# A change to a kernel

A Trainium2 kernel in Tile. Each change is traced through the code before it is run; then its result is given, and at the end why.

## The inputs

From the reference program:

~~~python
D_MODEL = 1024
BATCH = 1
SEQ = 2048
DEPTH = 1
HEAD_DIM = D_MODEL // 16
ATTN_HEADS = 6
ATTN_WIDTH = ATTN_HEADS * HEAD_DIM
ATTN_PATTERNS = ((128, 1), (512, 4), (2048, 16))
HEADS_PER_PATTERN = ATTN_HEADS // len(ATTN_PATTERNS)
CONV_GROUPS = 4
CONV_WIDTH = CONV_GROUPS * HEAD_DIM
CONV_TAPS = 31
LRU_HEADS = 6
LRU_WIDTH = LRU_HEADS * HEAD_DIM
LRU_CONV_TAPS = 4
LRU_C = 8.0
MIX_WIDTH = ATTN_WIDTH + CONV_WIDTH + LRU_WIDTH
D_FF = 4 * D_MODEL
RMS_EPS = 1e-6
LN_EPS = 1e-5
Q0 = 0
K0 = Q0 + ATTN_WIDTH
V0 = K0 + ATTN_WIDTH
CA0 = V0 + ATTN_WIDTH
CG0 = CA0 + CONV_WIDTH
LG0 = CG0 + CONV_WIDTH
LX0 = LG0 + LRU_WIDTH
IN_COLS = LX0 + LRU_WIDTH
kernel_name = "hymba_style_conv_dilattn_rglru_block"
_drawn_inputs = setup_inputs
def setup_inputs(seed: int = 0) -> dict:
    key = jax.random.key(seed)
    ks = jax.random.split(key, 20)
    n = jax.random.normal
    f32 = jnp.float32
    x = n(ks[0], (BATCH, SEQ, D_MODEL), f32)
    norm1_g = 1.0 + 0.02 * n(ks[1], (DEPTH, D_MODEL), f32)
    w_in = n(ks[2], (DEPTH, D_MODEL, IN_COLS), f32) * D_MODEL ** -0.5
    conv_dw_w = n(ks[3], (DEPTH, CONV_TAPS, CONV_WIDTH), f32) * CONV_TAPS ** -0.5
    conv_dw_b = 0.02 * n(ks[4], (DEPTH, CONV_WIDTH), f32)
    conv_ln_g = 1.0 + 0.02 * n(ks[5], (DEPTH, CONV_WIDTH), f32)
    conv_ln_b = 0.02 * n(ks[6], (DEPTH, CONV_WIDTH), f32)
    lru_conv_w = n(ks[7], (DEPTH, LRU_CONV_TAPS, LRU_WIDTH), f32) * LRU_CONV_TAPS ** -0.5
    lru_conv_b = 0.02 * n(ks[8], (DEPTH, LRU_WIDTH), f32)
    blk = LRU_WIDTH // LRU_HEADS
    lru_wa = n(ks[9], (DEPTH, LRU_HEADS, blk, blk), f32) * blk ** -0.5
    lru_ba = 0.02 * n(ks[10], (DEPTH, LRU_WIDTH), f32)
    lru_wx = n(ks[11], (DEPTH, LRU_HEADS, blk, blk), f32) * blk ** -0.5
    lru_bx = 0.02 * n(ks[12], (DEPTH, LRU_WIDTH), f32)
    a_c = jax.random.uniform(ks[13], (DEPTH, LRU_WIDTH), f32, 0.9, 0.999)
    a0 = a_c ** (1.0 / LRU_C)
    lru_lambda = jnp.log(a0) - jnp.log1p(-a0)
    w_out = n(ks[14], (DEPTH, MIX_WIDTH, D_MODEL), f32) * MIX_WIDTH ** -0.5
    norm2_g = 1.0 + 0.02 * n(ks[15], (DEPTH, D_MODEL), f32)
    w_up = n(ks[16], (DEPTH, D_MODEL, D_FF), f32) * D_MODEL ** -0.5
    w_down = n(ks[17], (DEPTH, D_FF, D_MODEL), f32) * D_FF ** -0.5
    final_g = 1.0 + 0.02 * n(ks[18], (D_MODEL,), f32)
    return {"x": x, "norm1_g": norm1_g, "w_in": w_in, "conv_dw_w": conv_dw_w, "conv_dw_b": conv_dw_b,
            "conv_ln_g": conv_ln_g, "conv_ln_b": conv_ln_b, "lru_conv_w": lru_conv_w, "lru_conv_b": lru_conv_b,
            "lru_wa": lru_wa, "lru_ba": lru_ba, "lru_wx": lru_wx, "lru_bx": lru_bx, "lru_lambda": lru_lambda,
            "w_out": w_out, "norm2_g": norm2_g, "w_up": w_up, "w_down": w_down, "final_g": final_g}
def setup_inputs(seed=0):
    import zlib
    import numpy as np
    out = dict(_drawn_inputs(seed))
    spreads = {}
    factors = {'norm1_g': 5.126,
     'conv_dw_b': 31.836,
     'conv_ln_g': 59.464,
     'conv_ln_b': 64.0,
     'lru_ba': 21.866,
     'lru_bx': 43.41,
     'norm2_g': 10.456,
     'final_g': 25.334,
     'lru_conv_b': 5.156}
    for name, (base, spread) in spreads.items():
        noise = np.random.default_rng([zlib.crc32(name.encode()), seed]).standard_normal(out[name].shape)
        drawn = base * np.exp(spread * noise) if base else spread * noise
        out[name] = __import__('jax').numpy.asarray(drawn.astype(out[name].dtype))
    for name, factor in factors.items():
        out[name] = (out[name] * factor).astype(out[name].dtype)
    return out
~~~

## The kernel

This version passes the check below. Parts that the changes do not touch are left out, as marked.

~~~python
import numpy as np
import concourse.bass as bass
import concourse.tile as tile
from concourse import mybir
F32 = mybir.dt.float32
F32R = mybir.dt.float32r
AF = mybir.ActivationFunctionType
OP = mybir.AluOpType
PSUM = bass.MemoryType.PSUM
P = 128
D = 1024
S = 2048
HS = 1024
NB = 512
KT = D // P
F = 4096
HD = 64
# ... lines 18 to 20 left out
NSET = FT // 2
# ... lines 22 to 29 left out
Q_T, K_T, V_T, CA_T, CG_T, LG_T, LX_T = 0, 3, 6, 9, 11, 13, 16
MIX_ORDER = [3, 4, 5, 6, 7, 0, 1, 2]
COLUMN_ORDER = ([11, 9, 12, 10, 0, 3, -1, 1, 4, 2, 5, 16, 13, 17, 14, 18, 15],
                [11, 9, 12, 10, 0, 3, 1, 4, 2, 5, 16, 13, 17, -1, 14, 18, 15])
VW = 3 * P
A11, A12, A22, S1, S2, S3, S4, A21 = range(8)
IN_SHARE, OUT_SHARE, UP_SHARE, DOWN_SHARE = 1.15, 0.7, 1.0, 1.0
# ... lines 37 to 70 left out
def body(tc, xt, w_in, w_v, w_out, w_up, w_down, vecs, lru_wa, lru_wx, consts, g_row, out, out_rows):
# ... lines 72 to 94 left out
    def X(i):
        return rounded[i // 4][:, i % 4 * HS:(i % 4 + 1) * HS]
    def ring(tiles):
        at = [0]
# ... lines 99 to 102 left out
    slot = ring([X(i) for i in range(24)])
    wide_ring = ring([X(24 + i // 2)[:, i % 2 * NB:(i % 2 + 1) * NB] for i in range(8)])
    tmp_tile = ring([fp.tile([P, NB], F32, name=f"tmp{i}") for i in range(3)])
    raw_tile = ring([fp.tile([P, NB], F32, name=f"raw{i}") for i in range(5)])
    row_tile = ring([fp.tile([P, HS], F32, name=f"row{i}") for i in range(2)])
    def z_tile():
        return zp.tile([P, HS], F32, name="z", tag="Z")
    def wide_tile():
        return wp.tile([P, HS + 32], F32, name="wide", tag="W")
    def work(h):
        return wide_tile() if h == 0 else mtile()
    def mtile():
        return mp.tile([P, 544], F32, name="m", tag="M")
# ... lines 116 to 121 left out
    def main_bank():
        taken[0] += 1
        return pm.tile([P, NB], F32, name="mm", tag="mm")
    def mix_bank():
        return px.tile([P, NB], F32, name="mb", tag="mb")
    def conv_bank():
        return pc.tile([P, NB], F32, name="cb", tag="cb")
    def low():
        return tc.high_priority(offset=LOW)
    def first():
        return tc.high_priority()
    zscr = tc.dram_tile([6, P, S], F32, name="zscr")
    vscr = tc.dram_tile([S, VW], F32, name="vscr")
# ... lines 135 to 139 left out
    rscr = tc.dram_tile([S], F32, name="rscr")
# ... lines 141 to 148 left out
    out_w = tc.dram_tile([KT, P, HS], F32, name="out_w")
    cscr = tc.dram_tile([P, HS], F32, name="cscr")
    down_w = tc.dram_tile([2 * KT, P, NB], F32, name="down_w")
    ident = cst.tile([P, P], F32, name="ident")
# ... lines 153 to 162 left out
    rcol = [cst.tile([P, HS // P], F32, name=f"rcol{h}") for h in range(2)]
# ... lines 164 to 168 left out
    def v(name, i=0, n=1):
        at = VEC[name][0] + i
        return vec[:, at:at + n]
    def setup():
        for m, w in enumerate((lru_wa, lru_wx)):
            raw = wide_tile()[:, :3 * P]
            nc.gpsimd.memset(raw, 0.0)
            for t in range(3):
                for j in range(2):
                    nc.sync.dma_start(raw[j * HD:(j + 1) * HD, t * P + j * HD:t * P + (j + 1) * HD], w[2 * t + j])
            gh, gl = X(22)[:, m * 3 * P:(m + 1) * 3 * P], X(23)[:, m * 3 * P:(m + 1) * 3 * P]
            split(raw, gh, gl)
            for part, a in ((m, gh), (2 + m, gl)):
                nc.sync.dma_start(gates_w.rearrange("t p n -> p t n")[:, :, part * P:(part + 1) * P],
                                  a.bitcast(F32).rearrange("p (t n) -> p t n", t=3))
        zero = cst.tile([P, 32], F32, name="zero")
        nc.gpsimd.memset(zero, 0.0)
        for t in range(2):
            nc.sync.dma_start(uscr[t][:, 0:32], zero)
        for t in range(3):
            nc.sync.dma_start(lscr[t][:, 0:32], zero)
        lam = v("lru_lambda", 0, 3)
        w = [splus[:, 3 * i:3 * i + 3] for i in range(5)]
        nc.scalar.activation(w[0], lam, AF.Abs)
        nc.scalar.activation(w[0], w[0], AF.Exp, scale=-1.0)
        nc.vector.tensor_scalar(w[1], w[0], 2.0, None, op0=OP.add)
        nc.vector.reciprocal(w[1], w[1])
        nc.vector.tensor_tensor(w[0], w[0], w[1], OP.mult)
        nc.vector.tensor_tensor(w[1], w[0], w[0], OP.mult)
        nc.vector.memset(w[2], 1.0 / 19)
        for n in range(17, 0, -2):
            nc.vector.tensor_tensor(w[2], w[2], w[1], OP.mult)
            nc.vector.tensor_scalar(w[2], w[2], 1.0 / n, None, op0=OP.add)
        nc.vector.scalar_tensor_tensor(w[2], w[2], 2.0, w[0], op0=OP.mult, op1=OP.mult)
        nc.vector.tensor_scalar(w[3], lam, -1.0, 0.0, op0=OP.mult, op1=OP.max)
        nc.vector.tensor_add(w[2], w[2], w[3])
        nc.vector.tensor_scalar(w[3], w[2], 8.0, None, op0=OP.mult)
        nc.vector.tensor_scalar(w[4], w[2], -8.0, None, op0=OP.mult)
    def split(raw, h, l, scale=None):
        if scale is None:
            nc.scalar.copy(h, raw)
            nc.vector.tensor_sub(l, raw, h.bitcast(F32))
        else:
            nc.scalar.activation(h, raw, AF.Copy, scale=scale)
            nc.vector.scalar_tensor_tensor(l, raw, scale, h.bitcast(F32), op0=OP.mult, op1=OP.subtract)
    def load_w(src):
        n = src.shape[-1]
        raw = raw_tile()[:, :n]
        nc.sync.dma_start(raw, src)
        h, l = wide_ring()[:, :n], wide_ring()[:, :n]
        split(raw, h, l)
        return h, l
    def products(banks, w, n, a, first_, last_):
        wh, wl = w
        ah, al = a
        sl = slice(n * P, (n + 1) * P)
        for b, bank in enumerate(banks):
            cols = slice(b * NB, (b + 1) * NB)
            nc.tensor.matmul(bank, wh[:, sl], ah[:, cols], start=first_, stop=False)
        for b, bank in enumerate(banks):
            cols = slice(b * NB, (b + 1) * NB)
            nc.tensor.matmul(bank, wh[:, sl], al[:, cols], start=False, stop=False)
        for b, bank in enumerate(banks):
            cols = slice(b * NB, (b + 1) * NB)
            nc.tensor.matmul(bank, wl[:, sl], ah[:, cols], start=False, stop=last_)
    def sum_squares(sq, k, blk, src):
        cols = slice(blk * NB, (blk + 1) * NB)
        if k == 0:
            nc.scalar.activation(sq[:, cols], src, AF.Square)
        else:
            t = tmp_tile()
            nc.scalar.activation(t, src, AF.Square)
            nc.vector.tensor_add(sq[:, cols], sq[:, cols], t)
    def total(bank, ones, pair):
        h, l = pair
        with first():
            nc.tensor.matmul(bank, ones, h, start=True, stop=False)
            nc.tensor.matmul(bank, ones, l, start=False, stop=True)
    def quarter_mean(bank, pair):
        nc.tensor.matmul(bank, ones_cr, pair[0], start=True, stop=False)
        nc.tensor.matmul(bank, ones_cr, pair[1], start=False, stop=True)
    def groups(tiles, first_pair, last_pair):
        out_, i = [], 0
        n = len(tiles)
        if first_pair:
            out_.append(tiles[:3])
            i = 3
        stop = n - 2 if last_pair else n
        while i < stop:
            out_.append(tiles[i:i + 1])
            i += 1
# ... lines 260 to 328 stand in the diff
                zc = z[:, cols]
                if t < CA_T:
                    g = t % 3
                    src = bank
                    if g == 1:
                        zc = zc.rearrange("p (r s) -> p s r", r=4)
                        src = bank.rearrange("p (s r) -> p s r", r=4)
                        r = r.rearrange("p (s r) -> p s r", r=4)
                    elif g == 2:
# ... lines 338 to 356 stand in the diff
                gates[t - CG_T] = z
            elif t < LX_T:
                nc.scalar.activation(z, z, AF.Gelu_apprx_tanh)
# ... lines 360 to 408 stand in the diff
        return nc.gpsimd
    def until(h, *tiles):
        while not all((h, t) in ready for t in tiles):
            yield 0
    def landing(h):
        for _ in range(2 if h else 4):
            yield 0
    def conv_taps(t0, n, early, tiles=(0, 1)):
        tile_, q = wide_tile if early else mtile, nc.sync if early else nc.gpsimd
        us, ys = [], []
        for t in tiles:
            us.append(tile_())
            q.dma_start(us[-1][:, :n + 30], uscr[t][:, t0 + 2:t0 + n + 32])
            ys.append(tile_()[:, :n])
        yield from landing(0 if early else 1)
        for k in range(TAPS):
            for t, u, a in zip(tiles, us, ys):
                w = v("conv_dw_w", t * TAPS + k)
                if k == 0:
                    nc.vector.tensor_scalar(a, u[:, 0:n], w, v("conv_dw_b", t), op0=OP.mult, op1=OP.add)
                else:
                    nc.vector.scalar_tensor_tensor(a, u[:, k:k + n], w, a, op0=OP.mult, op1=OP.add)
# ... lines 431 to 435 left out
    def conv_norm(t0, yc, early):
        tile_, q = wide_tile if early else mtile, nc.gpsimd
        s = tile_()[:, :NB]
        nc.vector.tensor_add(s, yc[0], yc[1])
        pair = work_pair(0 if early else 1)
        split(s, *pair)
        yield 1.4
        yield 0
        bank = conv_bank()
        total(bank, ones_cr, pair)
# ... lines 446 to 449 left out
        nc.scalar.activation(s, yc[0], AF.Square)
        nc.scalar.activation(q0, yc[1], AF.Square)
        yield 1.4
        nc.vector.tensor_add(q0, q0, s)
        pair = work_pair(0 if early else 1)
        split(q0, *pair)
        yield 1.4
        yield 0
        bank = conv_bank()
        total(bank, ones_cr, pair)
        yield 0
        nc.scalar.activation(s, bank, AF.Sqrt, bias=eps_l)
# ... lines 462 to 486 left out
    def lru_mixer(h):
        n = HS if h == 0 else NB
        for t0 in range(h * HS, (h + 1) * HS, n):
            for t in range(3):
# ... lines 491 to 503 left out
                for c in range(0, n, NB):
# ... lines 505 to 508 left out
                    for m, (dst, name) in enumerate(((r, "lru_ba"), (i, "lru_bx"))):
                        bank = mix_bank() if h and m else conv_bank()
                        wh, wl = (gw[:, part * P:(part + 1) * P] for part in (m, 2 + m))
# ... lines 512 to 539 left out
    def fetch_keys(h, g, bt, half):
        load = attn_loads(h).dma_start
        c0 = h * HS + bt * NB + half * 256
        back = (P, NB, HS)[g]
        own = slice(c0, c0 + 256)
        lead = 0 if c0 < back else P if g == 0 else 256
        width = lead + 256
        raw = mtile()[:, :NB]
        for a in range(2):
            ap = slice(a * HD, (a + 1) * HD)
            load(raw[ap, :].rearrange("p (j n) -> p j n", j=2), zscr[Q_T + g][:, own].rearrange("(j p) n -> p j n", j=2))
        lows = []
        for j in range(2 if lead else 1):
            kl = mtile_r()[:, :width if lead else NB]
            lows.append(kl)
            rows = slice(j * HD, (j + 1) * HD)
            for a in range(2):
                dst = kl[a * HD:(a + 1) * HD, :].bitcast(F32)
                if g == 0 and lead:
                    load(dst, zscr[K_T + g][rows, c0 - lead:c0 + 256])
                elif lead:
                    at = c0 // back * back
                    src = zscr[K_T + g][rows, at - back:at + back].rearrange("p (b n) -> p b n", b=2)
                    load(dst.rearrange("p (b n) -> p b n", b=2), src[:, :, c0 - at:c0 - at + 256])
                else:
                    load(dst.rearrange("p (j n) -> p j n", j=2), zscr[K_T + g][:, own].rearrange("(j p) n -> p j n", j=2))
        vv = mtile()[:, :width]
        vc = slice(g * P, (g + 1) * P)
        if g == 0:
            load(vv.rearrange("p (b c) -> p b c", c=P), vscr[c0 - lead:c0 + 256, vc].rearrange("(b p) c -> p b c", p=P))
        else:
            for at, t in ((lead, 0),) + (((0, back),) if lead else ()):
                dst = vv[:, at:at + 256].rearrange("p (u c) -> p u c", u=2)
                if g == 1:
                    base = h * HS + bt * NB - t
                    src = vscr[base:base + NB, vc].rearrange("(s r) c -> s r c", r=4)
                    load(dst, src[:, 2 * half:2 * half + 2, :])
                else:
                    base = h * HS - t
                    src = vscr[base:base + HS, vc].rearrange("(s r e) c -> s r e c", r=8, e=2)
                    at_r = bt * 4 + half * 2
                    for e in range(2):
                        load(dst[e * HD:(e + 1) * HD], src[:, at_r:at_r + 2, e, :])
        return raw, lows, vv, lead
    def split_keys(raw, lows, vv, lead):
        qs = mtile_r()
        nc.scalar.copy(qs, raw)
        nc.vector.tensor_sub(qs[HD:, :], raw[HD:, :], qs[HD:, :].bitcast(F32))
        keys = []
        for kl in lows:
            kh = mtile_r()[:, :kl.shape[-1]]
            nc.scalar.copy(kh, kl.bitcast(F32))
            nc.vector.tensor_sub(kl, kl.bitcast(F32), kh.bitcast(F32))
            keys += [(kh, kl)] if lead else [(kh[:, j * 256:(j + 1) * 256], kl[:, j * 256:(j + 1) * 256]) for j in range(2)]
        return qs, keys, vv, lead
# ... lines 595 to 601 stand in the diff
        sets = [(g, bt, half) for g in range(3) for bt in range(2) for half in range(2)]
        t0 = h * HS
        def bias_of(g):
            b = mtile()[:, :NB]
            attn_loads(h).dma_start(b, consts[:, g * NB:(g + 1) * NB])
            return b
        bias = bias_of(0)
        got = fetch_keys(h, *sets[0])
        yield from landing(h)
        qs, keys, vv, lead = split_keys(*got)
        yield 1.8
        ob, outs, turn, done = None, None, None, []
        turned = []
        def batch_end(g, bt, ob):
            nonlocal outs
            if g < 2:
                o = mtile()[:, :NB]
                if g == 0:
                    copies = [lambda: nc.scalar.copy(o, ob)]
                else:
                    copies = [lambda: nc.scalar.copy(o.rearrange("p (s r) -> p r s", r=4), ob.rearrange("p (r s) -> p r s", r=4))]
                saves = [lambda: stores(h).dma_start(oscr[g][:, t0 + bt * NB:t0 + (bt + 1) * NB], o)]
            else:
                if bt == 0:
                    outs = [mtile()[:, :NB] for _ in range(2)]
                oo = ob.rearrange("p (r s) -> p r s", r=8)
                copies = [lambda b=b, o=outs[b]: nc.scalar.copy(
# ... lines 629 to 631 left out
            if bt == 1:
                saves.append(lambda: store_stats(h, g))
            done.extend((copies, saves))
        def run_done():
            if done:
                for f in done.pop(0):
                    f()
        def values():
            nonlocal ob
            if turned[0][2] == 0:
                ob = mix_bank()
            for g, bt, u, prev, before, own, p, vv in reversed(turned):
                sl = slice(u * P, (u + 1) * P)
                for at in ((0, before), (P, own)):
                    if at[0] or prev:
                        for j in range(2):
                            hp = slice(j * HD, (j + 1) * HD)
                            c = slice(at[1] + j * HD, at[1] + (j + 1) * HD)
                            q = slice(j * 256 + at[0], j * 256 + at[0] + P)
# ... lines 651 to 656 left out
        for n, (g, bt, half) in enumerate(sets):
            for uu in range(2):
# ... lines 659 to 664 left out
                unit = g * 8 + bt * 4 + u
# ... lines 666 to 671 left out
                for j in range(2):
# ... lines 673 to 680 left out
                    src = sc if prev else sc[:, have:have + P]
# ... lines 682 to 699 left out
                def turn(g=g, bt=bt, u=u, prev=prev, before=before, own=own, sb=sb, vv=vv):
# ... lines 701 to 711 left out
                if uu and n + 1 < len(sets):
                    qs, keys, vv, lead = split_keys(*got)
# ... lines 714 to 734 left out
    def combine(h):
# ... lines 736 to 769 left out
        held = []
# ... lines 771 to 774 left out
        for b, g in parts:
            c = slice(t0 + b * NB, t0 + (b + 1) * NB)
            w = mtile()[:, :NB]
            for j in range(2):
                loads(h).dma_start(w[j * HD:(j + 1) * HD, :], wscr[g][j:j + 1, c].to_broadcast([HD, NB]))
            o = mtile()[:, :NB]
            loads(h).dma_start(o, oscr[g][:, c])
            held.append((c, g, w, o))
            yield 0
            yield 0
            if len(held) == 3:
# ... lines 786 to 788 left out
        while held:
# ... lines 790 to 792 left out
    def mixers(h):
        if h:
            yield from attention(h)
            yield from combine(h)
            yield from conv_rest(HS)
            yield from lru_mixer(h)
        else:
            yield from until(0, -1, Q_T, K_T)
            yield from attention(0)
            yield from until(0, "conv", *range(LG_T, LX_T + 3))
            yield from lru_mixer(0)
            yield from combine(0)
    def convolutions():
        yield from conv_whole(0, HS, True)
        ready.add((0, "conv"))
        yield from until(1, CA_T, CG_T)
        yield from conv_ahead(HS)
    aside, filler, chores, credit = [None], [None], [], [0.0]
    def chore():
        if chores and next(chores[0], chores) is chores:
            chores.pop(0)
    mains, seen = {}, [0]
    held_engines = (mybir.EngineType.PE, mybir.EngineType.DVE, mybir.EngineType.Activation)
    def step(gen):
        if gen[0] is None:
            return 0
        traced = nc.cur_bb.bb.instructions
        for i in traced[seen[0]:]:
            mains[i.engine] = i
# ... lines 822 to 828 stand in the diff
        if cost is None:
            gen[0] = None
        return cost or 0
    def tick(share):
        chore()
        credit[0] = min(credit[0] + share, 2.0 * share)
        if credit[0] <= 0:
            return
        cost = step(aside)
        credit[0] -= cost or step(filler)
    def hi(i):
        return X(i)[:, :NB]
    def lo(i):
        return X(i)[:, NB:]
    def f32(a):
        return a.bitcast(F32)
    def halves(raw, h, l):
        nc.scalar.copy(h, raw)
        nc.vector.tensor_sub(l, raw, f32(h))
# ... lines 848 to 858 left out
    def act_split(m, n):
        i = ACTS[m] + n
        halves(f32(lo(i)), hi(i), lo(i))
    def out_pair(w, pairs):
        if w in (2, 3):
            return X(20 + 2 * w), X(21 + 2 * w)
        i = w % 4 * 2
        return pairs[i:i + 2]
    def out_load(w, pairs):
        nc.sync.dma_start(f32(out_pair(w, pairs)[1]), out_w[CHANNELS[w]])
    def out_split(w, pairs):
        wh, wl = out_pair(w, pairs)
        halves(f32(wl), wh, wl)
    def out_matmuls(n, pairs, banks, ks):
        m, w = out_at(n)
        wh, wl = out_pair(w, pairs)
        bank = banks[n % 4]
        b0 = ACTS[m]
        for k in ks:
            sl = slice(k * P, (k + 1) * P)
            nc.tensor.matmul(bank, wh[:, sl], hi(b0 + k), start=k == 0, stop=False)
            nc.tensor.matmul(bank, wh[:, sl], lo(b0 + k), start=False, stop=False)
            nc.tensor.matmul(bank, wl[:, sl], hi(b0 + k), start=False, stop=k == KT - 1)
    def out_first(pairs):
        out_load(0, pairs)
# ... lines 884 to 894 stand in the diff
            out_load(3, pairs)
        for n0, n1 in ((0, 2), (2, 4), (4, 5), (5, 8)):
            act_load(h, 0, n0, n1)
    def low_tiles(h):
        lp = pool(f"low{h}", 1, side="right", reuse_waits="tile")
        wraw = lp.tile([P, 4 * NB], F32, name="wraw")
        more = [lp.tile([P, HS], F32R, name=f"pair{5 + i}") for i in range(3)]
        plain = lp.tile([P, 3 * NB], F32, name="low")
        rest = [lp.tile([P, NB], F32, name=f"low{i}") for i in range(13)]
        at = [wraw[:, i * NB:(i + 1) * NB] for i in range(4)] + [plain[:, i * NB:(i + 1) * NB] for i in range(3)] + rest
        return wraw, plain, at, more
    class Weights:
        def __init__(self, wraw, plain, at, pairs):
            self.wraw, self.plain, self.at, self.pairs = wraw, plain, at, pairs
        def load(self, f):
            at = self.at
            nc.sync.dma_start(at[2], w_up[f][:, 2 * NB:3 * NB])
            nc.sync.dma_start(at[0], w_up[f][:, 0:NB])
            nc.sync.dma_start(at[4 + f % 2 * 2], w_up[f][:, NB:2 * NB])
# ... lines 914 to 918 left out
        def first(self):
            halves(self.wraw[:, :HS], self.pairs[0], self.pairs[1])
# ... lines 921 to 930 left out
        def of(self, i, f):
            if i == 4:
                return self.pairs[6][:, :NB], self.pairs[6][:, NB:]
            n, c = {1: (0, 0), 6: (0, 1), 7: (2, 0), 5: (2, 1)}.get(i, (4, (i + f + 1) % 2))
            return [self.pairs[n + j][:, c * NB:(c + 1) * NB] for j in range(2)]
    def sp_order():
        queued, mark = [], [len(nc.cur_bb.bb.instructions)]
        def in_order():
            for i in nc.cur_bb.bb.instructions[mark[0]:]:
                if i.engine == mybir.EngineType.SP:
                    if queued:
                        tc.add_manual_dep(i, queued[-1].name, mybir.DependencyInfo(
# ... lines 943 to 946 left out
    def outproj(h, wts, banks, begun):
        at, pairs = wts.at, wts.pairs
        e_at = [mtile()[:, :NB] for _ in range(4)] if h else at[16:19]
        es = len(e_at)
        sq, sqt = (at[12], at[14]), at[19]
# ... lines 952 to 957 left out
        def residual(n):
            m, d, tok = where(n)
            nc.sync.dma_start(e_at[n % es], xt[d][:, tok])
        def evac(n):
            m, d, tok = where(n)
            k, e = d % 4, e_at[n % es]
            t = tiles[k]
            g = t[{(1, 0): A21, (1, 1): A22, (0, 0): A11, (0, 1): A12}[m, d // 4]]
            nc.scalar.activation(g, e, AF.Copy, scale=v("norm2_g", d))
            nc.sync.dma_start(xscr[d][:, tok], e)
            if d == 0:
                nc.scalar.activation(sq[m], e, AF.Square)
            else:
                nc.scalar.activation(sqt, e, AF.Square)
                nc.vector.tensor_add(sq[m], sq[m], sqt)
            if g is t[A22]:
                nc.sync.dma_start(ascr[k], g)
                nc.vector.tensor_add(t[S1], t[A21], g)
                if k < 2:
                    split_op(S1, k, t[S1])
            elif g is t[A11]:
                split_op(A11, k, g)
                nc.vector.tensor_sub(t[A21], g, t[A21])
                split_op(S3, k, t[A21])
                nc.vector.tensor_sub(g, t[A22], t[A21])
                split_op(S2, k, g)
            elif g is t[A12]:
                nc.vector.tensor_sub(t[A11], g, t[A11])
                if k < 2:
                    split_op(A12, k, g)
                    split_op(S4, k, t[A11])
        if not begun:
            out_second(h, pairs)
        in_order = sp_order()
# ... lines 992 to 1029 left out
    def up(h, wts, banks, rest, prologue):
        sq, tiles = rest
        at = wts.at
# ... lines 1033 to 1035 left out
        def product(i, f, bank, fresh):
            wh, wl = wts.of(i, f)
# ... lines 1038 to 1066 left out
        for f in range(NSET + 1):
            last = f == NSET - 1
# ... lines 1069 to 1117 left out
            elif not f:
                means = [(mtile_r(), mtile_r()) for m in range(2)]
# ... lines 1120 to 1166 left out
    def down_steps(h):
# ... lines 1168 to 1181 left out
        def t_load(t):
            n, kp = divmod(t, 8)
            i = PRODUCTS[n]
            def block(dst, a, b):
                rows = slice(16 * a + 2 * kp, 16 * a + 2 * kp + 2)
# ... lines 1187 to 1233 left out
    def down(h, steps, banks, hooks):
# ... lines 1235 to 1238 left out
        rp = pool(f"late{h}", 1, side="right", reuse_waits="tile")
        z0, z1 = (rp.tile([P, 4 * NB], F32, name=f"z{i}") for i in range(2))
        mrow = rp.tile([P, HS], F32, name="mrow")
        sq = {m: rp.tile([P, NB], F32, name=f"sum{m}") for m in (1, 0)}
# ... lines 1243 to 1250 left out
        def tok(m):
# ... lines 1252 to 1268 left out
        def finish(m, zs, load=None):
# ... lines 1270 to 1278 left out
            pair = mtile_r(), mtile_r()
# ... lines 1280 to 1302 left out
        def turn(bank, z, c):
# ... lines 1304 to 1369 left out
        def evac(i, j):
            if i == 1:
                nc.scalar.copy(part(u, j), banks[j])
            elif i == 7:
                nc.scalar.copy(part(vv, j), banks[j])
            elif i == 6:
                nc.vector.tensor_add(part(u, j), part(u, j), banks[j])
            else:
                z = {2: z0, 4: z1, 5: z0, 3: vv}[i]
                nc.vector.tensor_add(part(z, j), part(z, j), banks[j])
                if h and i == 5:
                    nc.vector.tensor_add(part(vv, j), part(vv, j), banks[j])
# ... lines 1382 to 1409 left out
        in_order = sp_order()
        for g in range(56):
            n, kp = divmod(g, 8)
# ... lines 1413 to 1416 left out
            if n == 6:
                hooks(kp)
            for x in range(8):
                j, kk = divmod(x, 2) if edge else (x % 4, x // 4)
# ... lines 1421 to 1425 left out
                elif kp == 7 and kk:
                    with first():
                        evac(i, j)
                if x in (3, 7) and (kp, x) not in ((7, 7), (0, 3)):
                    tick(DOWN_SHARE)
            if kp == 7:
                if i == 6:
                    nc.vector.tensor_add(vv, vv, u)
                elif i == 2:
                    chores.append(squares(0, z0, True))
                    nc.scalar.dma_start(yscr[:, :, tok(0)].rearrange("j p n -> p j n"), three(z0))
                elif i == 4:
                    chores.append(squares(1, z1, True))
                elif i == 5:
                    chores.append(finish(1, (z1, z0)))
            in_order()
        if h:
            return iter(())
        def again():
            nc.gpsimd.dma_start(three(z1), yscr[:, :, tok(0)].rearrange("j p n -> p j n"))
        return finish(0, (z1, vv), again)
# ... lines 1447 to 1477 stand in the diff
    seen[0] = len(nc.cur_bb.bb.instructions)
    main = pool("banks", 1, PSUM, reuse_waits="tile")
    banks = [main.tile([P, NB], F32, name=f"bank{i}") for i in range(4)]
    banks = banks[taken[0] % 4:] + banks[:taken[0] % 4]
    begun = 0
    for h in range(2):
        wraw, plain, at, more = low_tiles(h)
        pairs = pairs + more
        wts = Weights(wraw, plain, at, pairs)
        rest = outproj(h, wts, banks, begun)
        steps = down_steps(h)
# ... lines 1489 to 1491 left out
        def hooks(kp):
            if kp == 0:
                while aside[0] is not None:
                    tick(1e9)
            elif h == 0 and kp == 1:
                close("early0")
                nb = pool("xb1", 1, reuse_waits="tile")
                rounded[6] = nb.tile([P, 4 * HS], F32R, name="rounded7")
                state_["pairs"] = left_pairs(1)
            elif h == 0 and kp == 2:
                out_load(0, state_["pairs"])
            elif h == 0:
                for n0, n1 in ((), ((0, 2),), ((2, 4),), ((4, 5), (5, 6)), ((6, 8),), ())[kp - 2]:
                    act_load(1, 1, n0, n1)
                if kp in (3, 5, 6):
                    out_load({3: 1, 5: 2, 6: 3}[kp], state_["pairs"])
                if kp > 3:
                    act_split(1, 2 * kp - 8)
                    act_split(1, 2 * kp - 7)
                if kp == 5:
                    out_split(0, state_["pairs"])
        tail = down(h, steps, banks, hooks)
        close(f"second{h}")
        if h:
            while chores:
# ... lines 1517 to 1519 left out
        else:
            pairs = state_["pairs"]
            out_matmuls(0, pairs, banks, range(KT))
            out_second(1, pairs)
            while chores:
                chore()
            for _ in range(4):
# ... lines 1527 to 1570 left out
~~~

## The check

Each version is built for the chip and then run in the instruction-level simulator with its race detector on. The run must end, and the outputs must be finite and agree with the reference within bounds. A version can fail by a data race, a semaphore race, a deadlock, NaN or inf, wrong values, a read of memory that it has not written, or a refusal by the build. The simulator fills memory that was never written with NaN and refuses most reads of bytes that still belong to an earlier tile. Tile gives a tile its slot at its first write; tiles of one tag take their slots in the order in which the code first writes them, while other ready work may be reordered; a deadlock over slots is found when the kernel is built.

## Change 1, to the kernel above

~~~diff
--- before.py
+++ after.py
@@ -260,69 +260,114 @@
         if last_pair:
             out_.append(tiles[stop:])
         return out_
-    def project(src, group, acts, nk, evac, hook=None):
-        banks = [[main_bank() if i < 2 else mix_bank() for _ in range(2)] for i in range(len(group))]
-        w = {}
-        if not len(acts):
-            acts.between = lambda: w.update({0: load_w(src(group[0], 0))})
-        for k in range(nk):
-            while len(acts) < k + 1:
-                acts.more()
-            if hook is not None and k == hook[0]:
-                hook[1]()
-            for i, t in enumerate(group):
-                if k % 4 == 0 and (k or i not in w):
-                    w[i] = load_w(src(t, k // 4))
-                products(banks[i], w[i], k % 4, acts[k], k == 0, k == nk - 1)
-                tick(IN_SHARE)
-            while len(acts) < (min(k + 2, nk) if k < 4 else nk):
-                acts.more()
-        for i, t in enumerate(group):
-            evac(t, banks[i])
     last_x = [None]
     ready = set()
-    def inproj(h, after):
-        sq = row_tile()
-        class Acts(list):
-            between = None
-            def more(self):
-                k = len(self)
-                hh, ll = slot(), slot()
-                for blk in range(2):
+    in_order = [False]
+    def in_projections(hooks):
+        slots, units, begin = [], [], []
+        for h in range(2):
+            begin.append(len(slots))
+            for grp in groups(COLUMN_ORDER[h], h == 0, True):
+                for c0 in (0, 4) if grp[0] < 0 else (0,):
+                    now = {}
+                    for k in range(KT):
+                        for t in grp:
+                            if t < 0 or k % 4 == 0:
+                                q = slice(k // 4 * NB, (k // 4 + 1) * NB)
+                                src = w_v[k] if t < 0 else w_in[t if t < V_T else t - 3][:, q]
+                                units.append(dict(src=src, first=len(slots), lead=2 if t < 0 else 4))
+                                now[t] = units[-1]
+                            now[t]["last"] = len(slots)
+                            slots.append((h, grp, c0, k, t, now[t]))
+        turn = begin[1]
+        todo, at = [], 0
+        for n, u in enumerate(units):
+            at = max(at, u["first"] - u["lead"], units[n - 4]["last"] + 1 if n >= 4 else 0)
+            assert at <= u["first"]
+            def load(u=u):
+                raw = raw_tile()[:, :u["src"].shape[-1]]
+                nc.sync.dma_start(raw, u["src"])
+                return raw
+            def consume(raw, u=u):
+                n = raw.shape[-1]
+                u["pair"] = wide_ring()[:, :n], wide_ring()[:, :n]
+                split(raw, *u["pair"])
+            todo.append([at, len(todo), at - u["lead"] - 2, load, consume])
+        sq, r1 = row_tile(), row_tile()
+        acts = [[(slot(), slot()) for _ in range(KT)] for h in range(2)]
+        xw = [wide_tile() for _ in range(KT)]
+        def x_load(k):
+            for c in (slice(0, NB), slice(NB, HS)) if k == 0 else (slice(0, HS),):
+                last_x[0] = nc.sync.dma_start(xw[k][:, c], xt[k][:, c])
+                if k == 0 and c.start == 0:
+                    pump(0, 1)
+        def x_whole(k):
+            hh, ll = acts[0][k]
+            x = xw[k][:, :HS]
+            for c in (slice(0, NB), slice(NB, HS)) if k == 0 else (slice(0, HS),):
+                split(x[:, c], hh[:, c], ll[:, c], v("norm1_g", k))
+                if k == 0 and c.start == 0:
+                    consume_next()
+            if k == 0:
+                nc.scalar.activation(sq, x, AF.Square)
+            else:
+                nc.scalar.activation(x, x, AF.Square)
+                nc.vector.tensor_add(sq, sq, x)
+        for k in range(KT):
+            for blk in range(2):
+                i = 2 * k + blk
+                at = turn + (4 * i - 40 if k < 4 else 2 * i - 24 if k < 6 else (0, 2, 3, 5)[i - 12])
+                def load(k=k, blk=blk):
+                    raw = raw_tile()
+                    nc.sync.dma_start(raw, xt[k][:, HS + blk * NB:HS + (blk + 1) * NB])
+                    return raw
+                def consume(raw, k=k, blk=blk):
                     cols = slice(blk * NB, (blk + 1) * NB)
-                    raw = raw_tile()
-                    dma = nc.sync.dma_start(raw, xt[k][:, h * HS + blk * NB:h * HS + (blk + 1) * NB])
-                    if h == 0:
-                        last_x[0] = dma
+                    hh, ll = acts[1][k]
                     split(raw, hh[:, cols], ll[:, cols], v("norm1_g", k))
-                    with tc.high_priority(offset=-20 if h == 0 and k == 0 else 0):
-                        sum_squares(sq, k, blk, raw)
-                    if self.between is not None:
-                        self.between()
-                        self.between = None
-                self.append((hh, ll))
-        acts = Acts()
-        if h:
-            while len(acts) < KT:
-                acts.more()
-        cols_ = groups(COLUMN_ORDER[h], h == 0, True)
-        r1 = row_tile()
-        def norm():
+                    sum_squares(sq, k, blk, raw)
+                todo.append([at, len(todo), at - 6, load, consume])
+        todo.sort(key=lambda x: x[:2])
+        loaded = []
+        def pump(s, most=5):
+            while todo and len(loaded) < most and todo[0][2] <= s:
+                x = todo.pop(0)
+                loaded.append((x[0], x[4], x[3]()))
+        def consume_next():
+            at, do, raw = loaded.pop(0)
+            do(raw)
+        def means(h):
+            pairs = []
             for blk in range(2):
                 cols = slice(blk * NB, (blk + 1) * NB)
-                pair = [X((8 if h else 16) + i)[:, cols] for i in range(2)]
-                split(sq[:, cols], *pair)
-                bank = main_bank() if h else (mix_bank, conv_bank)[blk]()
-                quarter_mean(bank, pair)
+                pairs.append([X((8 if h else 16) + i)[:, cols] for i in range(2)])
+                split(sq[:, cols], *pairs[-1])
+            yield
+            for blk in range(2):
+                cols = slice(blk * NB, (blk + 1) * NB)
+                bank = mix_bank()
+                quarter_mean(bank, pairs[blk])
                 nc.scalar.activation(r1[:, cols], bank, AF.Sqrt, bias=eps_r, scale=MEAN)
+            yield
+            for blk in range(2):
+                cols = slice(blk * NB, (blk + 1) * NB)
                 nc.vector.reciprocal(r1[:, cols], r1[:, cols])
+            tok = slice(h * HS, (h + 1) * HS)
+            nc.gpsimd.dma_start(rscr[tok].rearrange("(a n) -> a n", a=1), r1[0:1, :])
+            rows = mtile()[0:8, 0:P]
+            nc.gpsimd.dma_start(rows, rscr[tok].rearrange("(c p) -> c p", p=P))
+            for _ in range(6):
+                yield
+            bank = mix_bank()
+            nc.tensor.transpose(bank[:, 0:HS // P], rows, ident[0:8, 0:8])
+            nc.scalar.copy(rcol[h], bank[:, :HS // P])
+            yield
         gates = {}
-        held = []
-        tok = slice(h * HS, (h + 1) * HS)
-        ptok = slice(32 + h * HS, 32 + (h + 1) * HS)
-        def evac(t, banks):
+        def evac(h, t, banks):
+            ready.add((h, t))
             z = z_tile()
-            ready.add((h, t))
+            tok = slice(h * HS, (h + 1) * HS)
+            ptok = slice(32 + h * HS, 32 + (h + 1) * HS)
             for b, bank in enumerate(banks):
                 cols = slice(b * NB, (b + 1) * NB)
                 r = r1[:, cols]
@@ -338,19 +383,16 @@
                         zc = z.rearrange("p (r s) -> p s r", r=16)[:, b * 32:(b + 1) * 32, :]
                         src = bank.rearrange("p (s r) -> p s r", r=16)
                         r = r.rearrange("p (s r) -> p s r", r=16)
-                    with first():
-                        if t < K_T:
-                            nc.vector.scalar_tensor_tensor(zc, src, HD ** -0.5, r, op0=OP.mult, op1=OP.mult)
-                        else:
-                            nc.vector.tensor_mul(zc, src, r)
+                    if t < K_T:
+                        nc.vector.scalar_tensor_tensor(zc, src, HD ** -0.5, r, op0=OP.mult, op1=OP.mult)
+                    else:
+                        nc.vector.tensor_mul(zc, src, r)
                 else:
-                    with first():
-                        nc.vector.tensor_mul(zc, bank, r)
-                    if CA_T <= t < CG_T:
-                        nc.vector.tensor_mul(zc, zc, gates[t - CA_T][:, cols])
+                    nc.vector.tensor_mul(zc, bank, r)
             if t < CA_T:
                 nc.sync.dma_start(zscr[t][:, tok], z)
             elif t < CG_T:
+                nc.vector.tensor_mul(z, z, gates[t - CA_T])
                 nc.sync.dma_start(uscr[t - CA_T][:, ptok], z)
             elif t < LG_T:
                 nc.scalar.activation(z, z, AF.Sigmoid)
@@ -360,49 +402,56 @@
                 nc.sync.dma_start(gscr[t - LG_T][:, tok], z)
             else:
                 nc.sync.dma_start(lscr[t - LX_T][:, ptok], z)
-        def project_v():
-            if h == 0:
-                nc.sync.dma_start(ident, consts[:, 6 * 256:])
-            nc.sync.dma_start(rscr[tok].rearrange("(a n) -> a n", a=1), r1[0:1, :])
-            rows = raw_tile()[0:8, 0:P]
-            nc.sync.dma_start(rows, rscr[tok].rearrange("(c p) -> c p", p=P))
-            bank = (main_bank if h else conv_bank)()
-            nc.tensor.transpose(bank[:, 0:HS // P], rows, ident[0:8, 0:8])
-            nc.scalar.copy(rcol[h], bank[:, :HS // P])
-            for c0 in range(0, HS // P, 4):
-                banks = [main_bank()[:, :VW] for _ in range(4)]
-                for k in range(KT):
-                    wh, wl = load_w(w_v[k])
-                    ah, al = acts[k]
-                    for i, bank in enumerate(banks):
-                        c = slice((c0 + i) * P, (c0 + i + 1) * P)
-                        nc.tensor.matmul(bank, ah[:, c], wh, start=k == 0, stop=False)
-                        nc.tensor.matmul(bank, ah[:, c], wl, start=False, stop=False)
-                        nc.tensor.matmul(bank, al[:, c], wh, start=False, stop=k == KT - 1)
-                    tick(1.5 * IN_SHARE)
-                for i, bank in enumerate(banks):
-                    c = c0 + i
-                    if i % 2 == 0:
-                        z = z_tile()
-                    o = z[:, i % 2 * NB:i % 2 * NB + VW]
-                    nc.vector.tensor_scalar(o, bank, rcol[h][:, c:c + 1], None, op0=OP.mult)
-                    nc.sync.dma_start(vscr[h * HS + c * P:h * HS + (c + 1) * P, :], o)
-        for n, grp in enumerate(cols_):
-            after(n)
-            if grp[0] < 0:
-                project_v()
-                ready.add((h, -1))
-                continue
-            src = lambda t, q: w_in[t if t < V_T else t - 3][:, q * NB:(q + 1) * NB]
-            if n == 0 and h == 0:
-                project(src, grp, acts, KT, evac, (KT - 2, norm))
-            elif n == 0:
-                project(src, grp, acts, KT, lambda t, b_: held.append((t, b_)))
-                norm()
-                for t, b_ in held:
-                    evac(t, b_)
+        def evac_v(h, c0, banks):
+            for i, bank in enumerate(banks):
+                c = c0 + i
+                if i % 2 == 0:
+                    z = z_tile()
+                o = z[:, i % 2 * NB:i % 2 * NB + VW]
+                nc.vector.tensor_scalar(o, bank, rcol[h][:, c:c + 1], None, op0=OP.mult)
+                nc.sync.dma_start(vscr[h * HS + c * P:h * HS + (c + 1) * P, :], o)
+        for k in range(KT):
+            x_load(k)
+            pump(0)
+        pump(0)
+        norms = {15 + begin[0]: means(0), 7 + turn: means(1)}
+        norm, banks, late = None, {}, []
+        for s, (h, grp, c0, k, t, unit) in enumerate(slots):
+            norm = norms.get(s, norm)
+            if norm is not None:
+                next(norm, None)
+            if s < 14 and (s == 0 or s % 2):
+                x_whole((s + 1) // 2)
+            while loaded and loaded[0][0] <= s:
+                consume_next()
+                pump(s)
+            pump(s)
+            hooks(s, begin, len(slots), h, grp, k, t)
+            if k == 0:
+                banks[t] = [main_bank() if i < 4 and (len(grp) < 3 or t != grp[2]) else mix_bank() for i in range(4 if t < 0 else 2)]
+            if t < 0:
+                wh, wl = unit["pair"]
+                ah, al = acts[h][k]
+                for i, bank in enumerate(banks[t]):
+                    c = slice((c0 + i) * P, (c0 + i + 1) * P)
+                    bank = bank[:, :VW]
+                    nc.tensor.matmul(bank, ah[:, c], wh, start=k == 0, stop=False)
+                    nc.tensor.matmul(bank, ah[:, c], wl, start=False, stop=False)
+                    nc.tensor.matmul(bank, al[:, c], wh, start=False, stop=k == KT - 1)
             else:
-                project(src, grp, acts, KT, evac)
+                products(banks[t], unit["pair"], k % 4, acts[h][k], k == 0, k == KT - 1)
+            if k == KT - 1 and t < 0:
+                evac_v(h, c0, [bank[:, :VW] for bank in banks[t]])
+                if c0:
+                    ready.add((h, -1))
+            elif k == KT - 1 and h and s < turn + KT:
+                late.append((h, t, banks[t]))
+            elif k == KT - 1 and t == grp[-1]:
+                for i in grp:
+                    evac(h, i, banks[i])
+            if late and s == turn + 10:
+                evac(*late.pop())
+            tick(IN_SHARE * (1.5 if t < 0 else 1.0))
     def loads(h):
         return nc.gpsimd
     def stores(h):
@@ -595,7 +644,7 @@
     def attention(h):
         queued = []
         def chain(i):
-            if queued:
+            if queued and not in_order[0]:
                 tc.add_manual_dep(i.ins, queued[-1].name, mybir.DependencyInfo(
                     mybir.DependencyClass.NoSync, mybir.DependencyReason.DATA), reason="chain")
             queued.append(i.ins)
@@ -822,7 +871,7 @@
         at = len(traced)
         cost = next(gen[0], None)
         for i in traced[at:]:
-            if i.engine in held_engines and i.engine in mains:
+            if i.engine in held_engines and i.engine in mains and not in_order[0]:
                 tc.add_manual_dep(i, mains[i.engine].name, mybir.DependencyInfo(
                     mybir.DependencyClass.NoSync, mybir.DependencyReason.DATA), reason="step")
         seen[0] = len(traced)
@@ -884,11 +933,10 @@
         out_load(1, pairs)
         for n0, n1 in ((0, 2), (2, 4), (4, 5), (5, 8)):
             act_load(0, 1, n0, n1)
-        last_act = next(i for i in reversed(nc.cur_bb.bb.instructions) if i.engine == mybir.EngineType.Activation)
-        with tc.issue_after(last_act):
-            out_split(0, pairs)
-            for n in range(KT):
-                act_split(1, n)
+    def out_ready(pairs):
+        out_split(0, pairs)
+        for n in range(KT):
+            act_split(1, n)
     def out_second(h, pairs):
         if not h:
             out_load(2, pairs)
@@ -1447,31 +1495,34 @@
     def run(gen):
         for _ in gen:
             pass
-    def during_first(n):
-        if n == 1:
-            with tc.issue_after(last_x[0].ins):
-                setup()
-        elif n == 2:
-            aside[0], filler[0] = mixers(0), convolutions()
-    inproj(0, during_first)
     def left_pairs(h):
         bp = pool(f"pairs{h}", 1, reuse_waits="tile")
         return [bp.tile([P, HS], F32R, name=f"pair{i}") for i in range(5)]
     pairs = []
-    def between(n):
-        if n in (4, 6, 8, 10):
-            with tc.issue_after(next(i for i in reversed(nc.cur_bb.bb.instructions) if i.engine == mybir.EngineType.Activation)):
-                i = n // 2 - 2
-                nc.scalar.dma_start(out_w[2 * i:2 * i + 2], w_out[2 * i:2 * i + 2])
-                nc.scalar.dma_start(down_w[4 * i:4 * i + 4], w_down[4 * i:4 * i + 4, :, 0:NB])
-        elif n == len(COLUMN_ORDER[1]) - 2:
+    def hooks(s, begin, n, h, grp, k, t):
+        if s == KT:
+            nc.gpsimd.dma_start(ident, consts[:, 6 * 256:])
+        elif s == 3 * KT + 2:
+            setup()
+        elif s == 4 * KT:
+            aside[0], filler[0] = mixers(0), convolutions()
+        i, r = divmod(s - begin[1] - 4 * KT, 2 * KT)
+        if 0 <= i < 4 and r == 0:
+            nc.scalar.dma_start(out_w[2 * i:2 * i + 2], w_out[2 * i:2 * i + 2])
+            nc.scalar.dma_start(down_w[4 * i:4 * i + 4], w_down[4 * i:4 * i + 4, :, 0:NB])
+        if s == n - KT:
             while aside[0] is not None or filler[0] is not None:
                 tick(1e9)
             credit[0] = 0.0
             close("wide")
             pairs.extend(left_pairs(0))
             out_first(pairs)
-    inproj(1, between)
+    engines = mybir.EngineType
+    in_order[0] = True
+    with tc.manual_schedule(engines={engines.PE, engines.DVE, engines.Activation, engines.SP, engines.Pool}):
+        in_projections(hooks)
+        out_ready(pairs)
+    in_order[0] = False
     close("pmain", "z", "plain")
     aside[0] = mixers(1)
     next(aside[0])
~~~

### Trace

1. Hunks in order.
 - Hunk 1: `project` and `inproj` become one `in_projections(hooks)`. It has a slot list, a sorted `todo` of loads, raw ring (5 tiles), wide ring (8 half tiles), `X` tiles, eight `wide_tile()`s for x, one shared `sq` and `r1`, and a generator `means`.
 - Hunks 2 and 3: `evac` loses `first()` and gates the whole z. V moves into the slot loop, and `rows` is an `mtile()` loaded on gpsimd. The means and the transpose use `mix_bank()`.
 - Hunks 4 and 5: manual deps are skipped while `in_order[0]`.
 - Hunk 6: `out_first` splits off `out_ready`.
 - Hunk 7: hooks go by slot number, and everything is traced under `tc.manual_schedule` over five engines.

2. Slot counts. `COLUMN_ORDER[0]` has 16 column tiles and one V: 16*8 + 2*8 = 144 slots, so `turn` = 144. The h=0 groups are [11,9,12] at 0..23, 10 at 24..31, 0 at 32..39, 3 at 40..47, V at 48..63, and [18,15] at 128..143. For h=1, tile 11 is 144..151 and tile 9 is 152..159.

3. Does the wide ring overwrite a pair in use? A unit takes two of 8 entries, and `units[n - 4]["last"] + 1` is a lower bound for its consumption.
 - First group: units 0,1,2 have firsts 0,1,2 and lasts 9,10,11. Unit 3 has at 8, unit 4 max(9, 10) = 10, unit 5 11; the firsts are 12,13,14.
 - V: at = first-2, and the bound from four back is first-3.
 - After V: at = first-3.
 - At the turn, the units with firsts 128,129,136,137 have lasts 134,135,142,143. The unit of 144 gets 140, that of 148 gets 144, that of 152 gets 148.
 The assert holds and the reuse follows the last matmul in trace order.

4. Is each raw tile consumed before the ring returns to it? `len(loaded) < most` with most 5 and five raw tiles: the sixth load is traced only after the oldest `consume_next`. Loads and consumes keep one order. `x_load(0)` loads unit 0 between the two halves of x, and `pump(0)` adds units 1 and 2; unit 3 has trigger 8-6 = 2 and is not taken. At s=0, `x_whole(0)` consumes unit 0 and the while loop units 1 and 2, so `u["pair"]` exists for slots 0, 1, 2. Every later item's trigger lies at least 4 slots before its at, and a full `loaded` is pumped inside the while loop, so a pair is never missing.

5. x for h=0: `x_whole` runs at 0,1,3,5,7,9,11,13 for k=0..7; k is first used at slot 3k. k=7 is ready at 13, used at 21. All eight x loads are traced before any `x_whole`. The W pool's `bufs` is not printed. With fewer than eight slots, would SP block? `x_load(6)` would wait for `x_whole(0)`, which needs `xw[0]` and unit 0, both issued earlier on SP; units 1 and 2 also come before `x_load(1)`. No cycle forms even then, with six slots.

6. x for h=1: `slot()` gives h=0 X(0..15), then h=1 X(16..23), X(0..7).
 - i=0 is at 104 on X(16), whose mean pair was used at 16.
 - i=6 is at 128 on X(22), used by setup at 26.
 - k=4 is at 136, 138 on X(0), X(1), whose last h=0 use is slot 129.
 - k=5 is at 140, 142 on X(2), X(3), last used at 131.
 - k=6 is at 144, 146 on X(4), X(5), last used at 133, needed at 150.
 - k=7 is at 147, 149 on X(6), X(7), needed at 151.
 Each write falls after the old use and before the new one.

7. Norm for h=0: the split of `sq` is at 15, after `x_whole(7)` at 13. The matmuls and Sqrt are at 16, the reciprocal and `rscr` at 17, the transpose at 23, evac later in 23. `ident` is loaded at s=8. `rcol[0]` is needed at 55.
 Is PSUM enough? Tile 12 holds two mix banks until 23. The old `norm` also took a `mix_bank` with both held, and their evacuation needed `r1`, so the passing code shows a third slot exists. At 16, block 0's bank is read by Sqrt before block 1's is written, so one free slot serves both, and at 23 the transpose uses it. Closed given slots from the free pool.

8. Norm for h=1: `norms` starts at 151. `sq` was completed at 149, and X(8), X(9) held acts[0][4], last used at 137. Sqrt writes the shared `r1` at 152; h=0's last evac is at 143. The reciprocal is at 153, and the held tile 11 is evacuated at 154, before tile 9 at 159. Tiles 11 and 9 hold four main banks together, as many as the later `main` pool takes. `gates[0]` is rewritten at 154 and read at 159.

9. The same step takes mix banks at 152 and 159 and an M tile at 153, while `mixers(0)` may be in flight. With every engine in trace order, a slot held by attention over a yield could block PE or Pool for ever if the pool were full. `ob = mix_bank()` can be open. The score banks (673-680) and the `bufs` of M and px are left out. `lru_mixer(0)` takes `conv_bank()` since h is 0 and starts only after tile 18 is ready at 143. The conv generator waits for (1, 9), ready at 159, so it holds no M tile at 153. This remains possible, not shown.

10. Filler against aside on conv banks: `conv_norm` holds a bank across `yield 0`. LRU begins only after `(0, "conv")`, so the two do not meet there. Whether attention takes a conv bank is not printed.

11. Program order is otherwise serially valid: each read traced follows its write. `ready.add` for V is after the second `evac_v`. conv starts at s=32, after tiles 11, 9, 12 (s=23) and 10 (s=31), so `uscr` is written. `setup` at 26 precedes both generators. `tensor_mul(z, z, gates[...])` has two SBUF inputs, both starting at partition 0. GpSimd gets only DMAs and memsets on SBUF or DRAM, never PSUM.

12. End: n-KT lies at k=4 of the last pair. The drain loop finishes aside and filler, for all the h=1 tiles conv needs are ready. `out_first` loads the mixers' outputs into `ACTS[1]` tiles; its value is not printed, but the h=1 activation layout is as before, and the loads now start later than before. `out_ready` splits them after all loads are traced.

13. Weighing: ring reuse, index arithmetic, r1/sq sharing and operand legality all close. The riskiest access is `bank = mix_bank()` in `means`. For h=0, the old `(mix_bank, conv_bank)[blk]()` proves the third slot; for h=1 beside attention, only unseen lines decide. A slot deadlock is the main alternative. The forecast is a pass.

Verdict before the run: it passes the check (chance of passing: 66 in 100).

### Result

The version passed the check.

## Why change 1 passed

A near version read memory that it had not written, or went out of bounds:

~~~text
RuntimeError: Attempt to read data for sbuf tensor ident_127 (id: 23) accessed memory that's uninitialized
~~~

From that version to this one:

~~~diff
--- before.py
+++ after.py
@@ -301,5 +301,5 @@
                 last_x[0] = nc.sync.dma_start(xw[k][:, c], xt[k][:, c])
                 if k == 0 and c.start == 0:
-                    pump(0)
+                    pump(0, 1)
         def x_whole(k):
             hh, ll = acts[0][k]
@@ -330,6 +330,6 @@
         todo.sort(key=lambda x: x[:2])
         loaded = []
-        def pump(s):
-            while todo and len(loaded) < 5 and todo[0][2] <= s:
+        def pump(s, most=5):
+            while todo and len(loaded) < most and todo[0][2] <= s:
                 x = todo.pop(0)
                 loaded.append((x[0], x[4], x[3]()))
@@ -411,5 +411,4 @@
                 nc.vector.tensor_scalar(o, bank, rcol[h][:, c:c + 1], None, op0=OP.mult)
                 nc.sync.dma_start(vscr[h * HS + c * P:h * HS + (c + 1) * P, :], o)
-        pump(-99)
         for k in range(KT):
             x_load(k)
@@ -1502,5 +1501,5 @@
     pairs = []
     def hooks(s, begin, n, h, grp, k, t):
-        if s == 3 * KT:
+        if s == KT:
             nc.gpsimd.dma_start(ident, consts[:, 6 * 256:])
         elif s == 3 * KT + 2:
~~~

Tracing order decides: a read needs its write traced before it. This rule comes from the message together with the code. The likely reader is `nc.tensor.transpose(bank[:, 0:HS // P], rows, ident[0:8, 0:8])`, since the message names only `ident`.

`means(0)` is advanced once per slot from slot 15, so it splits at 15, multiplies at 16 and stores `r1` at 17. The six yields of `for _ in range(6)` end slots 17 to 22, and the transpose is traced at 23. Within a slot `next(norm, None)` also runs ahead of `hooks(...)`.

The near version loaded `ident` at `if s == 3 * KT:`, slot 24, one slot after the transpose, hence the uninitialized read. `if s == KT:` loads it at slot 8. In the passing kernel before the change, `project_v` itself issued the load just ahead of the transpose.

The other differing lines do not touch `ident`. `pump(-99)` loads nothing, because the smallest trigger is 0 - 4 - 2 = -6. The limit `pump(0, 1)` lets only the first weight load go between the two halves of the first x tile, where plain `pump(0)` let three go. That changes only the order on SP.

The rings also hold: X(0) and X(1) are rewritten from slot 136, after their last first-half use at 129.

On a chip. No chip run of this version is shown, and a pass in the simulator leaves that open.

The trace in hindsight. Step 7 decided it: "`ident` is loaded at s=8" and "the transpose at 23" are both correct, though the pair was recorded in passing and step 13 ranked `bank = mix_bank()` as riskiest instead.

Step 3 is false as a general claim: "After V: at = first-3" holds for the unit with first 64 (at 61), but the next, first 68, gets 64, which is first-4. "The bound from four back is first-3" is also false for the first three V units, with firsts 48, 49 and 50: their bounds are 36, 40 and 44, and in the first half first-3 holds only from 51 on. The reuse conclusion stands.

The slot doubts of steps 5, 9 and 10 rested on unprinted pool sizes and left-out attention lines. The pass settles that no slot deadlock arises in the build. Step 12 rested on the unprinted `ACTS`.

To carry over. When a constant's load and its first reader are moved to separate slot-numbered hooks and generators, count the yields to find the reader's slot, and check which of the two runs first within a slot.
